# A change to a kernel

A Trainium2 kernel in raw Bass. Each change is traced through the code before it is run; then its result is given, and at the end why.

## The inputs

From the reference program:

~~~python
D_MODEL = 2048
BATCH = 1
SEQ = 256
DEPTH = 4
N_MIXERS = 4
N_SSD = (DEPTH + 3) // 4
N_FOX = (DEPTH + 2) // 4
N_MLA = (DEPTH + 1) // 4
N_S5 = DEPTH // 4
ALPHA = (2.0 * DEPTH) ** 0.25
BETA = (8.0 * DEPTH) ** -0.25
LN_EPS = 1e-5
RMS_EPS = 1e-6
Q_BLOCK = 128
SSD_EXPAND = 2
SSD_D_INNER = SSD_EXPAND * D_MODEL
SSD_HEADDIM = 64
SSD_HEADS = SSD_D_INNER // SSD_HEADDIM
SSD_GROUPS = 8
SSD_STATE = 128
SSD_CONV = 4
SSD_CHUNK = 128
SSD_CONV_DIM = SSD_D_INNER + 2 * SSD_GROUPS * SSD_STATE
SSD_IN_DIM = SSD_D_INNER + SSD_CONV_DIM + SSD_HEADS
DT_PROJ_SCALE = 0.1
FOX_HEADS = 16
FOX_HEAD_DIM = D_MODEL // FOX_HEADS
FOX_WIDTH = FOX_HEADS * FOX_HEAD_DIM
FOX_IN_DIM = 4 * FOX_WIDTH + FOX_HEADS
FGATE_PROJ_SCALE = 0.1
MLA_HEADS = 16
MLA_Q_RANK = 512
MLA_KV_RANK = 512
MLA_NOPE = 128
MLA_ROPE = 64
MLA_V = 128
MLA_WIDTH = MLA_HEADS * MLA_V
MLA_IN_DIM = MLA_Q_RANK + MLA_KV_RANK + MLA_ROPE + MLA_WIDTH
ROPE_BASE = 10000.0
S5_WIDTH = D_MODEL
S5_GROUP = 16
def setup_inputs(seed=0):
    out = dict(first_inputs(seed))
    for name, value in second_inputs(seed + 1).items():
        if name != "x":
            out[name + "_2"] = value
    return out
def setup_inputs(seed=0):
    import zlib
    import numpy as np
    out = dict(_drawn_inputs(seed))
    spreads = {}
    factors = {'ssd_conv_b': 5.59,
     'ssd_norm_w': 8.0,
     'mla_q_norm': 8.0,
     'mla_kv_norm': 8.0,
     's5_lambda_re': 64.0,
     's5_lambda_im': 64.0,
     's5_log_step': 64.0,
     's5_b_re': 64.0,
     's5_b_im': 64.0,
     's5_c_re': 64.0,
     's5_c_im': 64.0,
     's5_d': 6.666,
     's5_w_glu': 2.892,
     's5_b_glu': 8.0,
     'g_mix_2': 3.149,
     'diff_lambda_2': 4.531,
     'diff_subln_2': 5.566,
     'g_cross_2': 8.0,
     'g_mem_2': 8.0,
     'g_ffn_2': 4.094,
     'conv_b_2': 28.654,
     'g_final_2': 7.703}
    for name, (base, spread) in spreads.items():
        noise = np.random.default_rng([zlib.crc32(name.encode()), seed]).standard_normal(out[name].shape)
        drawn = base * np.exp(spread * noise) if base else spread * noise
        out[name] = jnp.asarray(drawn.astype(out[name].dtype))
    for name, factor in factors.items():
        out[name] = (out[name] * factor).astype(out[name].dtype)
    return out
~~~

## The kernel

This version passes the check below. Parts that the changes do not touch are left out, as marked.

~~~python
from contextlib import ExitStack
import numpy as np
import concourse.bass as bass
from concourse import mybir
F32 = mybir.dt.float32
F32R = mybir.dt.float32r
I32 = mybir.dt.int32
ACT = mybir.ActivationFunctionType
ALU = mybir.AluOpType
AX = mybir.AxisListType
P = 128
T = 256
TT = T // P
D = 2048
KC = D // P
N = 512
SLOT = 4 * N
RAWS = 2
PARTS = 4
LEAD = 3
# ... lines 21 to 24 left out
SSD_GROUPS, SSD_HEADS, SSD_INNER = 8, 64, 4096
# ... lines 26 to 29 left out
FOX_SLOT = SSD_GROUPS * 16 + 1
# ... lines 31 to 35 left out
FFN_SLOT = CROSS_SLOT + 8
SLOTS = FFN_SLOT + 11 * 12
def weight_stream(w):
    stream = np.zeros((SLOTS, P, SLOT), np.float32)
# ... lines 40 to 50 left out
    def columns(m, *ranges, rows=D):
        for r in range(0, rows, 4 * P):
            put(*[(m, r, 4, c, n) for c, n in ranges])
    def rows(m, r, k):
        for c in range(0, D, N):
            put((m, r, k, c, N))
    def narrow(m):
# ... lines 58 to 72 stand in the diff
            columns(w["fox_w_in"], *[(i * D + h * P, P) for i in range(4)])
            if h == 0:
                narrow(w["fox_w_in"][:, 4 * D:])
            if b and h == 4 * b + 1:
                rows(w["fox_w_out"], (b - 1) * N, 4)
    rows(w["fox_w_out"], 3 * N, 4)
# ... lines 79 to 120 left out
    for h in range(MIX_HEADS):
        q, step = mix_columns(h)
# ... lines 123 to 150 left out
C_ID, C_TRI, C_TRIQ, C_ONES = 0, 128, 256, 384
# ... lines 152 to 155 left out
C_NHALF = C_FREQ + 32
CONSTS = C_NHALF + 64
# ... lines 158 to 183 left out
def arrays(w):
# ... lines 185 to 188 left out
    con, hot, add = shape_constants()
# ... lines 190 to 221 left out
class At:
    def __init__(self, first, step=0, it=None):
        self.first, self.step, self.it = first, step, it
    def plus(self, k):
        return At(self.first + k, self.step, self.it)
    def half(self):
        assert self.step % 2 == 0
        return At(self.first // 2, self.step // 2, self.it)
    def times(self, k):
        return At(self.first * k, self.step * k, self.it)
    def value(self):
        return self.first if self.it is None else self.it * self.step + self.first
def wait(engine, sem, at, k=0):
    at = at.plus(k) if isinstance(at, At) else At(at + k)
    if at.it is not None:
        assert at.step + at.first > 0
        engine.wait_ge(sem, at.value())
    elif at.first > 0:
        engine.wait_ge(sem, at.first)
class Claims:
    def __init__(self):
        self.used, self.local, self.step, self.it = [0, 0], [0, 0], (0, 0), None
    def loop(self, it, step, start=1):
        self.it, self.step, self.local, self.start = it, step, [0, 0], start
    def end(self, iterations):
        assert self.local == list(self.step), self.local
        self.used = [u + iterations * s for u, s in zip(self.used, self.step)]
        self.loop(None, (0, 0))
    def claim(self, pair):
        if self.it is None:
            self.used[pair] += 1
            return At(self.used[pair] - 1)
        self.local[pair] += 1
        return At(self.used[pair] - self.start * self.step[pair] + self.local[pair] - 1, self.step[pair], self.it)
# ... lines 256 to 258 left out
def program(nc, a, keep):
    def sb(name, shape, dt=F32, within=keep):
        return within.enter_context(nc.sbuf_tensor(name, shape, dt))
    def sem(name):
        return keep.enter_context(nc.semaphore(name))
    acc = sb("acc", [P, TT, D])
    XH = sb("XH", [P, KC, T], F32R)
    XL = sb("XL", [P, KC, T], F32R)
    raw = sb("raw", [P, RAWS, SLOT])
# ... lines 268 to 271 left out
    con = sb("con", [P, CONSTS])
# ... lines 273 to 289 left out
    ident = con[:, C_ID:C_ID + P]
# ... lines 291 to 297 left out
    with ExitStack() as s:
        natbc = sb("natbc", [P, TT, 256], within=s)
        natx = sb("natx", [P, TT, N], within=s)
        natz = sb("natz", [P, TT, N], within=s)
# ... lines 302 to 313 left out
        acsg = sb("acsg", [P, TT, E8], within=s)
        acs = sb("acs", [P, TT, 64], within=s)
# ... lines 316 to 412 left out
    bank = [banks[:, i, :] for i in range(8)]
    pairs = [(bank[0], bank[1]), (bank[2], bank[3])]
    COPIES = 32
    acs_dram = nc.dram_tensor("acs_scratch", [SSD_HEADS, T], F32, kind="Internal").ap()
    cum_dram = nc.dram_tensor("cum_scratch", [FOX_HEADS, T], F32, kind="Internal").ap()
    rvec_dram = nc.dram_tensor("rvec_scratch", [COPIES, MIX_HEADS, N], F32, kind="Internal").ap()
    raw_loaded = [sem(f"raw_loaded{i}") for i in range(RAWS)]
    hi_ready = sem("hi_ready")
    lo_ready = sem("lo_ready")
# ... lines 422 to 427 stand in the diff
    xt_done = sem("xt_done")
    xh_ready = sem("xh_ready")
# ... lines 430 to 446 left out
    dt_ready = sem("dt_ready")
# ... lines 448 to 554 left out
    coT_done = sem("coT_done")
    coh_ready = sem("coh_ready")
    col_ready = sem("col_ready")
    fw_loaded = sem("fw_loaded")
    def slot_width(n):
        r = n.first + n.step - MIX_SLOT
        if not 0 <= r < CROSS_SLOT - MIX_SLOT:
            return SLOT
        return 4 * 384 if r < 8 or (r - 8) % 12 < 8 else 2 * N
    EARLY = {x + LEAD for x in (FOX_SLOT, MLA_SLOT, S5_SLOT, MIX_SLOT, CROSS_SLOT, FFN_SLOT)}
    def split_high(act, n, early=False):
        if n.it is None and (n.first >= SLOTS or (n.first in EARLY and not early)):
            return
        wait(act, raw_loaded[n.first % RAWS], n.half().times(16), 16)
        wait(act, slots_used, n, 1 - PARTS)
        at = slice(0, slot_width(n))
        nc.scalar.activation(WH[:, n.first % PARTS, at], raw[:, n.first % RAWS, at], ACT.Copy).then_inc(hi_ready, 1)
    def split_low(dve, n, early=False):
        if n.it is None and (n.first >= SLOTS or (n.first in EARLY and not early)):
            return
        wait(dve, hi_ready, n, 1)
        at = slice(0, slot_width(n))
        nc.vector.tensor_tensor(WL[:, n.first % PARTS, at], raw[:, n.first % RAWS, at],
                                WH[:, n.first % PARTS, at].bitcast(F32), ALU.subtract).then_inc(lo_ready, 1)
    def first_lows(pool, slot, r):
        pool.wait_ge(src_ready, 4 * (r - 1) + 2)
        for n in range(slot, slot + 2):
            pool.wait_ge(hi_ready, n + 1)
            pool.wait_ge(lo_ready, n)
# ... lines 584 to 588 left out
            ins.then_inc(lo_ready, 1)
    def products(pe, n, chunks, width, pair, first, last, xh=XH, xl=XL, k0=0, cols=None, done=True, only=None,
                 tts=range(TT)):
        wait(pe, lo_ready, n, 1)
        place = n.first % PARTS
        wh = WH[:, place, 0:chunks * width].rearrange("p (k n) -> p k n", k=chunks)
        wl = WL[:, place, 0:chunks * width].rearrange("p (k n) -> p k n", k=chunks)
        lo, hi = cols or (0, width)
        for k in only or range(chunks):
            for tt in tts:
                out = pairs[pair][tt][:, lo:hi]
                at = slice(tt * P, tt * P + P)
                start, stop = first and k == 0, last and k == chunks - 1
                nc.tensor.matmul(out, xh[:, k0 + k, at], wh[:, k, lo:hi], start=start, stop=False)
                nc.tensor.matmul(out, xh[:, k0 + k, at], wl[:, k, lo:hi], start=False, stop=False)
                ins = nc.tensor.matmul(out, xl[:, k0 + k, at], wh[:, k, lo:hi], start=False, stop=stop)
        if done:
            ins.then_inc(slots_used, 1)
    def products_across(pe, n, pair, s, ks=range(4)):
        wait(pe, lo_ready, n, 1)
# ... lines 609 to 621 left out
    def out_products_of(pe, claims, n, c, pair, chunks=4, first=0):
        wait(pe, free[pair], claims.claim(pair))
        products(pe, n.plus(c), chunks, N, pair, True, True, YH, YL, k0=first)
    def begin_half(pe, claims, slot, chunks, begun, c, upto):
        if begun[c] == 0 and c % 2 == 0:
            wait(pe, free[c // 2], claims.claim(c // 2))
        half_products(pe, At(slot + c), chunks, bank[c][:, :], 0, range(begun[c], upto))
        begun[c] = upto
    def last_products(pe, claims, slot, i, source, chunks=4, begun=(0, 0, 0, 0)):
        for tt in range(TT):
            for c in range(4):
                if c % 2 == 0 and (tt or not begun[c]):
                    wait(pe, free[c // 2], claims.claim(c // 2))
# ... lines 635 to 640 left out
    def half_products(pe, n, chunks, out, tt, ks):
        wait(pe, lo_ready, n, 1)
# ... lines 643 to 651 left out
    def first_products(pe, claims, n, width, pair, i, source):
        wait(pe, free[pair], claims.claim(pair))
        for s in range(2):
            pe.wait_ge(xl_ready, 8 * i + s + 1)
            products(pe, n.plus(s), 4, width, pair, s == 0, False, k0=4 * s, tts=(0,), done=False)
        turn_groups(pe, i, source, 4, 6)
        for s in range(2):
            pe.wait_ge(xl_ready, 8 * i + 4 + s + 1)
            products(pe, n.plus(s), 4, width, pair, s == 0, False, k0=4 * s, tts=(1,))
            turn_groups(pe, i, source, 6 + s, 7 + s)
        pe.wait_ge(xl_ready, 8 * i + 7)
        products(pe, n.plus(2), 4, width, pair, False, False, k0=8)
        pe.wait_ge(xl_ready, 8 * i + 8)
        products(pe, n.plus(3), 4, width, pair, False, True, k0=12)
    def add_half(dve, slot, tt, c):
# ... lines 667 to 673 left out
        if c % 2:
            ins.then_inc(free[c // 2], 1)
# ... lines 676 to 678 left out
    def add_out(dve, n, c, pair):
        wait(dve, slots_used, n, c + 1)
        for tt in range(TT):
            at = acc[:, tt, c * N:c * N + N]
            ins = nc.vector.tensor_tensor(at, at, pairs[pair][tt][:, :], ALU.add)
        ins.then_inc(free[pair], 1)
    def evacuate(act, dst, pair, n, width=N):
        wait(act, slots_used, n, 1)
        for tt in range(TT):
            ins = nc.scalar.activation(dst[:, tt, 0:width], pairs[pair][tt][:, 0:width], ACT.Copy)
        ins.then_inc(free[pair], 1)
# ... lines 690 to 694 left out
    def narrow_products(pe, n, out):
        wait(pe, lo_ready, n, 1)
        place = n.first % PARTS
        wh = WH[:, place, :].rearrange("p (k n) -> p k n", k=KC)
        wl = WL[:, place, :].rearrange("p (k n) -> p k n", k=KC)
        for k in range(KC):
            nc.tensor.matmul(out, wh[:, k, :], XH[:, k, :], start=k == 0, stop=False)
            nc.tensor.matmul(out, wl[:, k, :], XH[:, k, :], start=False, stop=False)
            ins = nc.tensor.matmul(out, wh[:, k, :], XL[:, k, :], start=False, stop=k == KC - 1)
        ins.then_inc(slots_used, 1)
    def turn_groups(pe, i, source, lo, hi):
        for q in range(lo, hi):
# ... lines 707 to 713 stand in the diff
            for k in range(4):
                ins = nc.tensor.transpose(bank[4 + q % 4][:, k * P:k * P + P],
                                          source[:, tt, (c + k) * P:(c + k + 1) * P], ident)
            ins.then_inc(xt_done, 1)
    def turn_high(act, i, lo=0, hi=8):
        for q in range(lo, hi):
            tt, c = q // 4, 4 * (q % 4)
            if i == 5:
                act.wait_ge(slots_used, CKV_SLOT + 2 * (q % 4) + 2)
            act.wait_ge(xt_done, 8 * i + q + 1)
            nc.scalar.activation(XH[:, c:c + 4, tt * P:tt * P + P],
                                 bank[4 + q % 4][:, :].rearrange("p (k t) -> p k t", k=4), ACT.Copy).then_inc(xh_ready, 1)
    def turn_low(dve, i, lo=0, hi=8):
        for q in range(lo, hi):
            tt, c = q // 4, 4 * (q % 4)
            dve.wait_ge(xh_ready, 8 * i + q + 1)
            at = (slice(None), slice(c, c + 4), slice(tt * P, tt * P + P))
            nc.vector.tensor_tensor(XL[at], bank[4 + q % 4][:, :].rearrange("p (k t) -> p k t", k=4),
                                    XH[at].bitcast(F32), ALU.subtract).then_inc(xl_ready, 1)
    def scale_residual(dve):
        for tt in range(TT):
            nc.vector.tensor_scalar(acc[:, tt, :], acc[:, tt, :], ALPHA, None, ALU.mult)
        dve.drain()
# ... lines 737 to 740 left out
        for tt in range(TT):
            nc.vector.bn_stats(stats[:, tt, c, :], source[:, tt, c * N:c * N + N])
    def last_out(dve, slot, i, norm, begun=False):
# ... lines 744 to 754 left out
        if i is not None:
            turn_low(dve, i, 2, 6)
            dve.wait_ge(lo_ready, slot + 3 + LEAD)
# ... lines 758 to 775 left out
    def aggregate(dve, tt, of=stats):
# ... lines 777 to 795 left out
        def norm(dve, tt, of=stats):
# ... lines 797 to 814 left out
        for tt in range(TT):
# ... lines 816 to 825 left out
    def load_norm(pool, r):
        if r > 1:
            pool.wait_ge(src_ready, 4 * (r - 1))
        pool.dma_start(gain[:, :], a["gains"][r - 1, :].partition_broadcast(P)).then_inc(norm_loaded, 16)
        if r in LAYER_NORMS:
            pool.dma_start(offs[:, :], a["ln_b"][LAYER_NORMS.index(r), :].partition_broadcast(P)).then_inc(norm_loaded, 16)
    def ssd_tensor(pe, claims):
# ... lines 833 to 846 left out
        def diagonal(g, c):
# ... lines 848 to 850 left out
                wait(pe, state_ready, g, 1)
            for e in range(E8):
# ... lines 853 to 881 stand in the diff
                    source = natx[:, tt, k * P:k * P + P] if k < 4 else natbc[:, tt, (k - 4) * P:(k - 3) * P]
                    ins = nc.tensor.transpose(bank[4 + k // 2][:, (k % 2) * T + tt * P:(k % 2) * T + tt * P + P],
# ... lines 884 to 890 stand in the diff
                    nc.tensor.transpose(bank[4 + tt][:, k * P:k * P + P], xc[:, k, tt * P:tt * P + P], ident)
            nc.tensor.transpose(bank[6][:, 0:P], xc[:, 4, 0:P], ident).then_inc(back_done, 1)
            for c in range(TT):
# ... lines 894 to 929 stand in the diff
            act.drain().then_inc(dt_rows, 1)
        def high_out(g):
            wait(act, yt_done, g, 1)
            for k in range(4):
                ins = nc.scalar.activation(YH[:, k, :], bank[6 + k // 2][:, (k % 2) * T:(k % 2) * T + T], ACT.Copy,
                                           scale=nwg(g, k))
            ins.then_inc(yh_ready, 1)
# ... lines 937 to 994 stand in the diff
    def nwg(g, k):
        if g.it is None:
            return nw[:, 4 * g.first + k:4 * g.first + k + 1]
        return nw[:, bass.ds(g.it * 4 + (4 * g.first + k), 1)]
    def ssd_vector(dve):
        dve.wait_ge(params_loaded, 16 * 5)
        nc.vector.tensor_scalar(hrow[:, :], hrow[:, :], 0.5, None, ALU.mult)
        def time_steps(n):
            wait(dve, slots_used, n, 1)
# ... lines 1004 to 1009 stand in the diff
            nc.vector.reciprocal(t4, acsT)
            nc.vector.scalar_tensor_tensor(acsT, acsT, -1.0, t2, ALU.add, ALU.subtract)
            dve.drain()
            nc.vector.tensor_tensor(acsT, acsT, t4, ALU.mult)
            dve.drain()
            nc.vector.tensor_tensor(t3, t3, acsT, ALU.subtract)
            dve.drain()
            nc.vector.scalar_tensor_tensor(t1, t1, 0.0, t3, ALU.max, ALU.add)
            dve.drain()
            nc.vector.tensor_scalar(dtaT, t1, hcol[:, 1:2], -1.0, ALU.mult, ALU.mult)
            nc.vector.tensor_scalar(dtT, t1, 0.5, None, ALU.mult)
            dve.drain()
            for c in range(TT):
                nc.vector.tensor_tensor_scan(acsT[:, c * P:c * P + P], ones[0:64, :], dtaT[:, c * P:c * P + P], 0.0,
                                             ALU.mult, ALU.add)
            dve.drain().then_inc(dt_asked, 1)
        def time_columns():
            dve.wait_ge(dt_turned, 1)
            for i, x in enumerate((dt, acs, ea)):
                ins = nc.vector.tensor_copy(x[:, :, :].rearrange("p t h -> p (t h)"), bank[6][:, i * P:i * P + P])
            ins.then_inc(dt_ready, 1)
            dve.drain()
        def heads(x, g, lo=0, n=E8):
            if g.it is None:
                return x[:, g.first * E8 + lo:g.first * E8 + lo + n]
            return x[:, bass.ds(g.it * E8 + (g.first * E8 + lo), n)]
# ... lines 1036 to 1046 left out
        def seg(g, k):
# ... lines 1048 to 1051 left out
            for e in range(4):
                h = 4 * half + e
                ins = nc.vector.tensor_scalar(decay[:, k % 2, e, :], arow[:, h, c * P:c * P + P],
                                              acsg[:, c, h:h + 1], 0.0, ALU.subtract, ALU.min)
            ins.then_inc(seg_ready, 1)
        def weighted(g, k):
            c, half = k // 2, k % 2
# ... lines 1059 to 1074 stand in the diff
                bc = slice(32 + g.first, 48, 8)
                nc.vector.tensor_copy(cwg[:, :, 4:6], cw[:, :, bc])
            else:
                xs = bass.ds(g.it * 4, 4)
# ... lines 1079 to 1090 stand in the diff
                    b = bank[4 + k // 2][:, (k % 2) * T:(k % 2) * T + T]
                    if j == 0:
                        ins = nc.vector.tensor_scalar(xc[:, k, :], b, cwg[:, 3, k:k + 1], cwg[:, 4, k:k + 1],
                                                      ALU.mult, ALU.add)
                    else:
# ... lines 1096 to 1111 stand in the diff
                                        wide(heads(dt[:, tt, :], g)), ALU.mult)
                nc.vector.tensor_tensor(by_head(dx[:, tt, :]), by_head(bank[4 + tt][:, :]),
                                        wide(heads(hrow[:, :], g)), ALU.mult)
            dve.drain()
            nc.vector.tensor_tensor(by_head(xdte[:, :]), by_head(xdt[:, 0, :]), wide(heads(ea[:, 0, :], g)),
                                    ALU.mult).then_inc(xdt_ready, 1)
            wait(dve, cb_done, g, 1)
# ... lines 1119 to 1149 stand in the diff
                                           natz[:, :, :].rearrange("p t n -> p (t n)"), ALU.add, ALU.mult)
            wait(dve, ydiag_done, g.times(2), 2)
            nc.vector.tensor_tensor(yn[:, 1, :], bank[5][:, :], dx[:, 1, :], ALU.add).then_inc(y_read, 1)
            wait(dve, yoff_done, g, 1)
            nc.vector.tensor_tensor(by_head(xdte[:, :]), by_head(bank[4][:, :]), wide(heads(ea[:, 1, :], g)),
# ... lines 1155 to 1158 left out
            nc.vector.tensor_tensor(yn[:, :, :], yn[:, :, :], natz[:, :, :], ALU.mult).then_inc(gated, 1)
            wait(dve, squared, g, 1)
            nc.vector.tensor_scalar(powin[:, 0:TT], ss[:, :], 1.0 / (4 * N), RMS_EPS, ALU.mult,
                                    ALU.add).then_inc(pow_asked, 1)
            wait(dve, pow_done, g, 1)
# ... lines 1164 to 1172 stand in the diff
    def load_decay_rows(pool, g):
        if g.it is None:
            rows = acs_dram[g.first * E8:g.first * E8 + E8, :]
        else:
            wait(pool, seg_ready, g.times(4))
            rows = acs_dram[bass.ds(g.times(E8).value(), E8), :]
        pool.dma_start(arow[:, :, :].rearrange("p h t -> p (h t)"),
                       rows.rearrange("h t -> (h t)").partition_broadcast(P)).then_inc(arow_loaded, 16)
    def ssd_pool(pool):
        pool.wait_ge(dt_rows, 1)
# ... lines 1183 to 1188 stand in the diff
        power(pool, At(SSD_GROUPS))
        served_pool[0] += SSD_GROUPS
# ... lines 1191 to 1212 left out
    def scores(pe, m, kind):
# ... lines 1214 to 1217 left out
        for c in range(2 if kind == "diff" else 1):
            rows = slice(64 * c, 64 * c + 64) if kind == "diff" else slice(0, P)
# ... lines 1220 to 1244 left out
        for tt in range(TT):
            ins = nc.tensor.transpose(bank[7][:, T + tt * P:T + tt * P + P], yh[:, tt, :], ident)
        ins.then_inc(headT_done, 1)
    def head_to_sbuf(act, m, p, pair, n, kind):
        wait(act, slots_used, n, 1)
        wait(act, head_ready, m, -1)
        for tt in range(TT):
            ins = nc.scalar.activation(nat[:, p, tt, 0:WIDTH[kind]], pairs[pair][tt][:, 0:WIDTH[kind]], ACT.Copy)
        ins.then_inc(free[pair], 1)
# ... lines 1254 to 1331 left out
        for tt in range(TT):
# ... lines 1333 to 1350 left out
        for tt in range(TT):
# ... lines 1352 to 1358 left out
    def fox_tensor(pe, claims):
# ... lines 1360 to 1368 left out
        def body(m, n, first):
            o = 0
            for h in range(4):
# ... lines 1372 to 1375 left out
                else:
                    wait(pe, free[pair], claims.claim(pair))
# ... lines 1378 to 1406 left out
    def last_heads_tensor(pe, claims, m, kind, slot, i, source, chunks=4, begun=None):
# ... lines 1408 to 1477 left out
    def fox_vector(dve):
        def forget_gates(n):
            dve.wait_ge(params_loaded, 16 * 6)
# ... lines 1481 to 1544 left out
    def mla_tensor(pe, claims):
        first_products(pe, claims, At(MLA_SLOT), N, 0, 2, acc)
        wait(pe, free[1], claims.claim(1))
# ... lines 1548 to 1551 left out
        wait(pe, free[1], claims.claim(1))
        products(pe, At(z), 4, N, 1, True, False)
        pe.wait_ge(kpe_rows, 1)
        for tt in range(TT):
# ... lines 1556 to 1569 left out
        for tt in range(TT):
# ... lines 1571 to 1575 left out
        def up_queries(n, pair):
            wait(pe, free[pair], claims.claim(pair))
# ... lines 1578 to 1598 left out
        def body(m, n):
# ... lines 1600 to 1604 left out
            wait(pe, free[1], claims.claim(1))
# ... lines 1606 to 1745 left out
    def mla_vector(dve):
        dve.wait_ge(params_loaded, 16 * 8)
# ... lines 1748 to 1751 left out
        for tt in range(TT):
# ... lines 1753 to 1890 left out
    def s5_tensor(pe, claims):
        def across(i, ks=range(4)):
            pair, s = BLOCK5[i]
            if s == 0 and ks[0] == 0:
                wait(pe, free[pair], claims.claim(pair))
# ... lines 1896 to 1964 left out
        def gate(j, i, pair):
            wait(pe, free[pair], claims.claim(pair))
# ... lines 1967 to 1979 left out
    def s5_scalar(act):
# ... lines 1981 to 2023 left out
        def keep_z(b):
            act.wait_ge(slots_used, n + 16 + 4 * b + 4)
            pair = b % 2
            nc.scalar.activation(z5[:, 4 * b:4 * b + 4, :].rearrange("p c t -> p (c t)"),
                                 banks[:, 2 * pair:2 * pair + 2, :].rearrange("p b n -> p (b n)"),
                                 ACT.Copy).then_inc(free[pair], 1)
# ... lines 2030 to 2037 left out
        stack(0, (1, 4), range(16)).then_inc(free[0], 1)
        for c in range(CHUNKS5):
# ... lines 2040 to 2048 left out
            if 2 <= c < 8:
# ... lines 2050 to 2052 left out
                else:
                    stack(b, (0, 4), range(8, 16)).then_inc(free[b % 2], 1)
# ... lines 2055 to 2076 left out
        def glu(j, pair, last):
            nc.scalar.activation(tz5[:, :, :], z5[:, 4 * j:4 * j + 4, :], ACT.Tanh, scale=0.5).then_inc(ztanh_ready, 1)
            act.wait_ge(slots_used, n + last + 1)
# ... lines 2080 to 2082 left out
            ins.then_inc(free[pair], 1)
            act.drain().then_inc(gtanh5_ready, 1)
        def high_gated(j, last):
            act.wait_ge(o5_ready, j + 1)
            if last:
                act.wait_ge(slots_used, n + last)
# ... lines 2089 to 2111 left out
    def s5_vector(dve):
# ... lines 2113 to 2190 left out
        dve.wait_ge(xt_done, 32)
# ... lines 2192 to 2255 left out
        for tt in range(TT):
# ... lines 2257 to 2356 left out
    def memory_tensor(pe, claims):
        for j in range(2):
            wait(pe, free[j], claims.claim(j))
# ... lines 2360 to 2366 left out
        wait(pe, free[1], claims.claim(1))
# ... lines 2368 to 2375 left out
    def memory_scalar(act):
# ... lines 2377 to 2389 left out
        ins.then_inc(free[1], 1)
        act.drain().then_inc(kT_ready, 1)
    def memory_vector(dve):
# ... lines 2393 to 2405 left out
        dve.wait_ge(xt_done, 40)
        for tt in range(TT):
# ... lines 2408 to 2415 left out
    def memory_pool(pool):
# ... lines 2417 to 2431 left out
        for q in range(0, P, COPIES):
            for lo, keys, first in ((0, P, 255), (P, T, 127)):
                rows = bass.AP(rvec_dram.tensor, first - q, [[MIX_HEADS * N - 1, COPIES], [N, MIX_HEADS], [1, keys]])
                pool.dma_start(toep[q:q + COPIES, :, lo:lo + keys], rows).then_inc(toep_loaded, 16)
        load_norm(pool, 7)
    def mix_tensor(pe, claims):
        def body(m, n, kind, before, first):
            for h in range(2):
# ... lines 2440 to 2442 left out
                wait(pe, free[h], claims.claim(h))
# ... lines 2444 to 2530 left out
    def cross_tensor(pe, claims):
# ... lines 2532 to 2553 left out
        wait(pe, free[1], claims.claim(1))
# ... lines 2555 to 2587 left out
    def cross_vector(dve):
# ... lines 2589 to 2607 left out
        for tt in range(TT):
# ... lines 2609 to 2611 left out
        ins.then_inc(free[1], 1)
# ... lines 2613 to 2620 left out
    def ffn_tensor(pe, claims):
# ... lines 2622 to 2630 left out
        def body(i, n, first):
            if first:
                first_products(pe, claims, n, N, 0, 7, src)
            else:
                wait(pe, free[0], claims.claim(0))
# ... lines 2636 to 2644 left out
            else:
                wait(pe, free[1], claims.claim(1))
# ... lines 2647 to 2650 left out
            if not first:
                for c in range(1, 4):
                    out_products_of(pe, claims, n.plus(4), c, 1 - c % 2)
                wait(pe, free[1], claims.claim(1))
# ... lines 2655 to 2694 left out
    def ffn_vector(dve):
# ... lines 2696 to 2745 left out
        with dve.Fori(1, FF_BLOCKS) as it:
            body(At(0, 1, it), At(FFN_SLOT - 4, 12, it), False)
        hidden(At(FF_BLOCKS - 1))
        low(At(FF_BLOCKS - 1))
        last_out(dve, SLOTS - 4, None, rms_norm(9, acc, src))
# ... lines 2751 to 2761 stand in the diff
        sp.wait_ge(lo_ready, SLOTS - RAWS)
        sp.dma_start(raw[:, (SLOTS - 1) % RAWS, :], a["stream"][SLOTS - 1]).then_inc(raw_loaded[(SLOTS - 1) % RAWS], 16)
        for tt in range(TT):
            sp.wait_ge(src_ready, 32 + 2 * tt + 2)
            sp.dma_start(a["y"][tt * P:tt * P + P, :], src[:, tt, :]).then_inc(out_stored, 16)
# ... lines 2767 to 2778 stand in the diff
        norm_powers(pool, FOX_SLOT, 1)
        load_norm(pool, 2)
# ... lines 2781 to 2788 left out
        pool.dma_start(angi[:, :], a["positions"]).then_inc(params_loaded, 16)
        pool.dma_start(latw[:, :], a["lat_w"].rearrange("o h -> (o h)").partition_broadcast(P)).then_inc(params_loaded, 16)
# ... lines 2791 to 2809 left out
        load_norm(pool, 8)
        norm_powers(pool, FFN_SLOT, 8)
        load_norm(pool, 9)
        pool.dma_start(fw[:, :, :], a["ff_taps"]).then_inc(fw_loaded, 16)
        norm_powers(pool)
    @block.scalar
    def _(act):
# ... lines 2817 to 2823 stand in the diff
        s5_scalar(act)
        memory_scalar(act)
        turn_high(act, 5, 0, 6)
        split_high(act, At(MIX_SLOT + LEAD), True)
        turn_high(act, 5, 6, 8)
# ... lines 2829 to 2831 left out
    @block.vector
    def _(dve):
# ... lines 2834 to 2842 stand in the diff
        fox_vector(dve)
        dve.wait_ge(xt_done, 24)
        scale_residual(dve)
# ... lines 2846 to 2856 left out
        claims = Claims()
# ... lines 2858 to 2870 left out
    data = arrays(inputs)
# ... lines 2872 to 2878 left out
~~~

## The check

Each version is built for the chip and then run in the instruction-level simulator with its race detector on. The run must end, and the outputs must be finite and agree with the reference within bounds. A version can fail by a data race, a semaphore race, a deadlock, NaN or inf, wrong values, a read of memory that it has not written, or a refusal by the build. The simulator fills memory that was never written with NaN and refuses most reads of bytes that still belong to an earlier tile. The race detector takes semaphore waits and drains, with what follows from them, as order. Queue order serves between TensorE's matmuls and transposes, except in the row-tile case below; on another engine it does not order a compute instruction's write after an earlier compute instruction's read, whatever the distance. It also counts as data races, when nothing orders them, two engines on one PSUM bank and 32-partition quadrant, reads included; two matmuls from different row tiles of one tiling mode into one bank and quadrant; and two Pool instructions in which different Q7 cores both read or both write the same 16 partitions, the cores being counted from each operand's start partition. A wait on an engine's compute instruction covers its earlier compute instructions. Most reads of SBUF or PSUM bytes last written under another tensor's name are refused, padding included.

## Change 1, to the kernel above

~~~diff
--- before.py
+++ after.py
@@ -58,15 +58,18 @@
         stream[at[0]].reshape(P, KC, P)[:, :, :m.shape[1]] = m.reshape(KC, P, -1).transpose(1, 0, 2)
         at[0] += 1
     g = w["ssd_w_in"]
-    for i in range(SSD_GROUPS + 1):
-        if i < SSD_GROUPS:
-            columns(g, (8192 + i * P, P), (9216 + i * P, P))
-            if i == 0:
-                narrow(g[:, 10240:])
-            columns(g, (4096 + i * N, N))
-            columns(g, (i * N, N))
+    def shared(i):
+        columns(g, (8192 + i * P, P), (9216 + i * P, P))
+    shared(0)
+    narrow(g[:, 10240:])
+    for i in range(SSD_GROUPS):
+        columns(g, (4096 + i * N, N))
+        columns(g, (i * N, N))
         if i:
             rows(w["ssd_w_out"], (i - 1) * N, 4)
+        if i + 1 < SSD_GROUPS:
+            shared(i + 1)
+    rows(w["ssd_w_out"], (SSD_GROUPS - 1) * N, 4)
     assert at[0] == FOX_SLOT
     for b in range(5):
         for h in range(4 * b, min(4 * b + 4, FOX_HEADS)):
@@ -422,6 +425,7 @@
     slots_used = sem("slots_used")
     free = [sem("pair0_free"), sem("pair1_free")]
     params_loaded = sem("params_loaded")
+    ident_loaded = sem("ident_loaded")
     x_loaded = [sem(f"x_loaded{tt}") for tt in range(TT)]
     norm_loaded = sem("norm_loaded")
     src_ready = sem("src_ready")
@@ -707,7 +711,7 @@
             tt, c = q // 4, 4 * (q % 4)
             if i == 0:
                 pe.wait_ge(x_loaded[tt], 16)
-                pe.wait_ge(params_loaded, 80)
+                pe.wait_ge(ident_loaded, 16)
             else:
                 pe.wait_ge(src_ready, 4 * turn_after[i] + 2 * tt + c // 8 + 1)
             wait(pe, xl_ready, 8 * i + q - 3)
@@ -853,29 +857,21 @@
                 ins = nc.tensor.matmul(bank[4 + c][:, e * 64:e * 64 + 64], em[:, c, e, :],
                                        xdt[:, c, e * 64:e * 64 + 64], start=True, stop=True)
             ins.then_inc(ydiag_done, 1)
-        def group(g, n, first):
-            if first:
-                first_products(pe, claims, n, 256, 0, 0, acc)
-            else:
-                wait(pe, free[0], claims.claim(0))
-                for s in range(4):
-                    products(pe, n.plus(s), 4, 256, 0, s == 0, s == 3, k0=4 * s)
-            if first:
-                narrow_products(pe, n.plus(4), bank[7][:, 0:T])
-                n = n.plus(1)
-            else:
+        def group(g, n, first, last):
+            if not first:
                 turn_out(g.plus(-1))
             wait(pe, free[1], claims.claim(1))
             for s in range(4):
-                products(pe, n.plus(4 + s), 4, N, 1, s == 0, s == 3, k0=4 * s)
+                products(pe, n.plus(s), 4, N, 1, s == 0, s == 3, k0=4 * s)
             if first:
                 turn_rows()
-                pe.wait_ge(dt_ready, 1)
             wait(pe, free[0], claims.claim(0))
-            products(pe, n.plus(8), 4, N, 0, True, False)
+            products(pe, n.plus(4), 4, N, 0, True, False)
             wait(pe, nat_ready, g.times(2), 1)
             wait(pe, y_read, g.times(3))
-            if not first:
+            if first:
+                pe.wait_ge(dt_ready, 1)
+            else:
                 wait(pe, yl_ready, g)
             for k in range(6):
                 for tt in range(TT):
@@ -884,7 +880,7 @@
                                               source, ident)
             ins.then_inc(turned, 1)
             for s in range(1, 4):
-                products(pe, n.plus(8 + s), 4, N, 0, False, s == 3, k0=4 * s)
+                products(pe, n.plus(4 + s), 4, N, 0, False, s == 3, k0=4 * s)
             wait(pe, x_silu, g, 1)
             for tt in range(TT):
                 for k in range(4):
@@ -894,36 +890,47 @@
                 ins = nc.tensor.matmul(bank[7][:, c * P:c * P + P], xc[:, 4, c * P:c * P + P],
                                        xc[:, 5, c * P:c * P + P], start=True, stop=True)
             ins.then_inc(cb_done, 1)
-            o = n.plus(12)
-            if not first:
-                out_products_of(pe, claims, o, 0, 1)
-            if not first:
-                out_products_of(pe, claims, o, 1, 0)
-            if not first:
-                out_products_of(pe, claims, o, 2, 1)
+            o = n.plus(8)
+            if first:
+                wait(pe, free[1], claims.claim(1))
+            for c in range(3):
+                if first:
+                    products(pe, o.plus(c), 4, 256, 1, c == 0, False, k0=4 * c)
+                else:
+                    out_products_of(pe, claims, o, c, 1 - c % 2)
             diagonal(g, 0)
             wait(pe, bnat_ready, g, 1)
             nc.tensor.matmul(bank[5][:, :], bnat[:, :], xdte[:, :], start=True, stop=True).then_inc(state_done, 1)
-            if not first:
+            if first:
+                products(pe, o.plus(3), 4, 256, 1, False, True, k0=12)
+            else:
                 out_products_of(pe, claims, o, 3, 0)
             diagonal(g, 1)
             wait(pe, y_read, g.times(3), 1)
             nc.tensor.matmul(bank[4][:, :], xc[:, 5, P:T], state[:, :], start=True, stop=True).then_inc(yoff_done, 1)
-        group(At(0), At(0), True)
-        with pe.Fori(1, SSD_GROUPS) as it:
+            if not first and not last:
+                wait(pe, free[0], claims.claim(0))
+                for s in range(4):
+                    products(pe, n.plus(12 + s), 4, 256, 0, s == 0, s == 3, k0=4 * s)
+        first_products(pe, claims, At(0), 256, 0, 0, acc)
+        narrow_products(pe, At(4), bank[7][:, 0:T])
+        group(At(0), At(5), True, False)
+        with pe.Fori(1, SSD_GROUPS - 1) as it:
             claims.loop(it, (4, 3))
-            group(At(0, 1, it), At(-3, 16, it), False)
-            claims.end(SSD_GROUPS - 1)
+            group(At(0, 1, it), At(1, 16, it), False, False)
+            claims.end(SSD_GROUPS - 2)
+        group(At(SSD_GROUPS - 1), At(1 + 16 * (SSD_GROUPS - 1)), False, True)
         turn_out(At(SSD_GROUPS - 1))
         wait(pe, yl_ready, SSD_GROUPS)
         last_products(pe, claims, FOX_SLOT - 4, 1, acc)
     def ssd_scalar(act):
-        def time_steps():
+        def time_steps_one():
             act.wait_ge(dt_asked, 1)
             nc.scalar.activation(t2, t2, ACT.Exp, scale=-1.0)
             nc.scalar.activation(hcol[:, 1:2], hcol[:, 1:2], ACT.Exp)
             act.drain()
             nc.scalar.activation(t3, t2, ACT.Ln, bias=1.0).then_inc(dt_exp, 1)
+        def time_steps_two():
             act.wait_ge(dt_asked, 2)
             nc.scalar.activation(eaT[:, 0:P], acsT[:, 0:P], ACT.Exp, scale=-1.0, bias=acsT[:, P - 1:P])
             nc.scalar.activation(eaT[:, P:T], acsT[:, P:T], ACT.Exp)
@@ -937,58 +944,63 @@
         def exps(g, k):
             wait(act, seg_ready, g.times(4), k + 1)
             nc.scalar.activation(decay[:, k % 2, :, :], decay[:, k % 2, :, :], ACT.Exp).then_inc(decay_ready, 1)
-        def group(g, n, first):
+        def group(g, n, first, last):
+            if not first:
+                high_out(g.plus(-1))
             for s in range(4):
                 split_high(act, n.plus(s + LEAD))
             wait(act, gated, g)
-            evacuate(act, natbc, 0, n.plus(3), 256)
-            if first:
-                time_steps()
-                split_high(act, n.plus(4 + LEAD))
-                n = n.plus(1)
-            else:
-                high_out(g.plus(-1))
-            for s in range(4, 8):
-                split_high(act, n.plus(s + LEAD))
-            evacuate(act, natx, 1, n.plus(7))
+            evacuate(act, natx, 1, n.plus(3))
             act.drain().then_inc(nat_ready, 1)
-            for s in range(8, 10):
+            for s in range(4, 6):
                 split_high(act, n.plus(s + LEAD))
             wait(act, conv_ready, g, 1)
             wait(act, ydiag_done, g.times(2))
             nc.scalar.activation(em[:, :, :, :].rearrange("p c e t -> p (c e t)")[:, 0:6 * T],
                                  xc[:, :, :].rearrange("p k t -> p (k t)"), ACT.Tanh, scale=0.5).then_inc(tanh_ready, 1)
-            split_high(act, n.plus(10 + LEAD))
+            split_high(act, n.plus(6 + LEAD))
             wait(act, back_done, g, 1)
             wait(act, state_done, g)
             nc.scalar.activation(bnat[:, :], bank[6][:, 0:P], ACT.Copy).then_inc(bnat_ready, 1)
-            split_high(act, n.plus(11 + LEAD))
+            split_high(act, n.plus(7 + LEAD))
             wait(act, normed, g)
-            evacuate(act, natz, 0, n.plus(11))
+            evacuate(act, natz, 0, n.plus(7))
             exps(g, 0)
-            if not first:
-                split_high(act, n.plus(12 + LEAD))
+            split_high(act, n.plus(8 + LEAD))
             act.drain()
             nc.scalar.activation(tz[:, :, :], natz[:, :, :], ACT.Tanh, scale=0.5).then_inc(nat_ready, 1)
             exps(g, 1)
-            if not first:
-                split_high(act, n.plus(13 + LEAD))
+            split_high(act, n.plus(9 + LEAD))
             exps(g, 2)
-            if not first:
-                split_high(act, n.plus(14 + LEAD))
+            split_high(act, n.plus(10 + LEAD))
             wait(act, state_done, g, 1)
             wait(act, yoff_done, g)
             nc.scalar.activation(state[:, :], bank[5][:, :], ACT.Copy, scale=0.25).then_inc(state_ready, 1)
             exps(g, 3)
-            if not first:
-                split_high(act, n.plus(15 + LEAD))
+            split_high(act, n.plus(11 + LEAD))
+            if first:
+                evacuate(act, natbc, 1, n.plus(11), 256)
+            elif not last:
+                split_high(act, n.plus(12 + LEAD))
             wait(act, gated, g, 1)
             for tt in range(TT):
                 ins = nc.scalar.activation(tz[:, tt, :], yn[:, tt, :], ACT.Square, accum_out=ss[:, tt:tt + 1])
             act.drain().then_inc(squared, 1)
-        group(At(0), At(0), True)
-        with act.Fori(1, SSD_GROUPS) as it:
-            group(At(0, 1, it), At(-3, 16, it), False)
+            if not first and not last:
+                for s in range(13, 16):
+                    split_high(act, n.plus(s + LEAD))
+                evacuate(act, natbc, 0, n.plus(15), 256)
+        for s in range(1, 3):
+            split_high(act, At(s + LEAD))
+        evacuate(act, natbc, 0, At(3), 256)
+        split_high(act, At(3 + LEAD))
+        time_steps_one()
+        split_high(act, At(4 + LEAD))
+        time_steps_two()
+        group(At(0), At(5), True, False)
+        with act.Fori(1, SSD_GROUPS - 1) as it:
+            group(At(0, 1, it), At(1, 16, it), False, False)
+        group(At(SSD_GROUPS - 1), At(1 + 16 * (SSD_GROUPS - 1)), False, True)
         wait(act, slots_used, FOX_SLOT - 4)
         high_out(At(SSD_GROUPS - 1))
         last_splits(act, FOX_SLOT - 4, 1)
@@ -1004,6 +1016,8 @@
             nc.vector.tensor_scalar(t1, bank[7][0:64, 0:T], hcol[:, 0:1], None, ALU.add)
             dve.drain()
             nc.vector.scalar_tensor_tensor(t2, t1, -1.0, t1, ALU.mult, ALU.max).then_inc(dt_asked, 1)
+            split_low(dve, At(3 + LEAD))
+            split_low(dve, At(4 + LEAD))
             dve.wait_ge(dt_exp, 1)
             nc.vector.tensor_scalar(acsT, t2, 1.0, None, ALU.add)
             dve.drain()
@@ -1059,16 +1073,8 @@
             wait(dve, decay_ready, g.times(4), k + 1)
             nc.vector.tensor_tensor(em[:, c, 4 * half:4 * half + 4, :], decay[:, k % 2, :, :],
                                     cbm[:, c:c + 1, :].to_broadcast([P, 4, P]), ALU.mult).then_inc(m_ready, 1)
-        def group(g, n, first):
-            for s in range(4):
-                split_low(dve, n.plus(s + LEAD))
-            if first:
-                time_steps(n.plus(4))
-                for s in range(4, 9):
-                    split_low(dve, n.plus(s + LEAD))
-                n = n.plus(1)
-                time_columns()
-            else:
+        def group(g, n, first, last):
+            if not first:
                 low_out(g.plus(-1))
             if g.it is None:
                 xs = slice(4 * g.first, 4 * g.first + 4)
@@ -1079,12 +1085,20 @@
                 for j in range(2):
                     nc.vector.tensor_copy(cwg[:, :, 4 + j:5 + j], cw[:, :, bass.ds(g.it + (32 + 8 * j), 1)])
             nc.vector.tensor_copy(cwg[:, :, 0:4], cw[:, :, xs])
-            for c in range(TT):
-                nc.vector.tensor_copy(acsg[:, c, :], heads(acs[:, c, :], g))
+            if not first:
+                for c in range(TT):
+                    nc.vector.tensor_copy(acsg[:, c, :], heads(acs[:, c, :], g))
+            for s in range(2):
+                split_low(dve, n.plus(s + LEAD))
             if first:
-                dve.drain()
-            for s in range(4, 4 if first else 8):
+                time_columns()
+                for c in range(TT):
+                    nc.vector.tensor_copy(acsg[:, c, :], heads(acs[:, c, :], g))
+            for s in range(2, 4):
                 split_low(dve, n.plus(s + LEAD))
+            if first:
+                dve.wait_ge(xt_done, 8)
+                scale_residual(dve)
             wait(dve, turned, g, 1)
             for j in range(4):
                 for k in range(6):
@@ -1096,16 +1110,16 @@
                         ins = nc.vector.scalar_tensor_tensor(xc[:, k, j:T], b[:, 0:T - j], cwg[:, 3 - j, k:k + 1],
                                                              xc[:, k, j:T], ALU.mult, ALU.add)
                 if j == 1:
-                    split_low(dve, n.plus(8 + LEAD))
+                    split_low(dve, n.plus(4 + LEAD))
                 if j < 3:
                     dve.drain()
             ins.then_inc(conv_ready, 1)
-            split_low(dve, n.plus(9 + LEAD))
+            split_low(dve, n.plus(5 + LEAD))
             wait(dve, tanh_ready, g, 1)
             flat = xc[:, :, :].rearrange("p k t -> p (k t)")
             nc.vector.scalar_tensor_tensor(flat, em[:, :, :, :].rearrange("p c e t -> p (c e t)")[:, 0:6 * T], 1.0,
                                            flat, ALU.add, ALU.mult).then_inc(x_silu, 1)
-            split_low(dve, n.plus(10 + LEAD))
+            split_low(dve, n.plus(6 + LEAD))
             wait(dve, back_done, g, 1)
             for tt in range(TT):
                 nc.vector.tensor_tensor(by_head(xdt[:, tt, :]), by_head(bank[4 + tt][:, :]),
@@ -1119,31 +1133,31 @@
             nc.vector.tensor_tensor(cbm[:, :, :], bank[7][:, 0:T].rearrange("p (c t) -> p c t", c=TT),
                                     triq.unsqueeze(1).to_broadcast([P, TT, P]), ALU.mult).then_inc(cb_ready, 1)
             seg(g, 0)
-            split_low(dve, n.plus(11 + LEAD))
+            split_low(dve, n.plus(7 + LEAD))
             weighted(g, 0)
-            o = n.plus(12)
-            if not first:
-                split_low(dve, n.plus(12 + LEAD))
+            o = n.plus(8)
+            split_low(dve, n.plus(8 + LEAD))
             seg(g, 1)
             if not first:
                 add_out(dve, o, 0, 1)
             weighted(g, 1)
-            if not first:
-                split_low(dve, n.plus(13 + LEAD))
+            split_low(dve, n.plus(9 + LEAD))
             seg(g, 2)
             if not first:
                 add_out(dve, o, 1, 0)
             weighted(g, 2)
+            split_low(dve, n.plus(10 + LEAD))
             if not first:
-                split_low(dve, n.plus(14 + LEAD))
                 add_out(dve, o, 2, 1)
             wait(dve, ydiag_done, g.times(2), 1)
             nc.vector.tensor_tensor(yn[:, 0, :], bank[4][:, :], dx[:, 0, :], ALU.add).then_inc(y_read, 1)
             seg(g, 3)
             weighted(g, 3)
+            split_low(dve, n.plus(11 + LEAD))
             if not first:
-                split_low(dve, n.plus(15 + LEAD))
                 add_out(dve, o, 3, 0)
+                if not last:
+                    split_low(dve, n.plus(12 + LEAD))
             wait(dve, nat_ready, g.times(2), 2)
             nc.vector.scalar_tensor_tensor(natz[:, :, :].rearrange("p t n -> p (t n)"),
                                            tz[:, :, :].rearrange("p t n -> p (t n)"), 1.0,
@@ -1164,9 +1178,16 @@
             for tt in range(TT):
                 ins = nc.vector.tensor_scalar(yn[:, tt, :], yn[:, tt, :], powout[:, tt:tt + 1], 0.5, ALU.mult, ALU.mult)
             ins.then_inc(normed, 1)
-        group(At(0), At(0), True)
-        with dve.Fori(1, SSD_GROUPS) as it:
-            group(At(0, 1, it), At(-3, 16, it), False)
+            if not first and not last:
+                for s in range(13, 16):
+                    split_low(dve, n.plus(s + LEAD))
+        for s in range(1, 3):
+            split_low(dve, At(s + LEAD))
+        time_steps(At(4))
+        group(At(0), At(5), True, False)
+        with dve.Fori(1, SSD_GROUPS - 1) as it:
+            group(At(0, 1, it), At(1, 16, it), False, False)
+        group(At(SSD_GROUPS - 1), At(1 + 16 * (SSD_GROUPS - 1)), False, True)
         low_out(At(SSD_GROUPS - 1))
         asked["pow"] += SSD_GROUPS
         last_out(dve, FOX_SLOT - 4, 1, layer_norm(1))
@@ -1183,6 +1204,7 @@
         pool.dma_start(acs_dram, acsT).then_inc(acs_stored, 16)
         pool.wait_ge(acs_stored, 16)
         load_decay_rows(pool, At(0))
+        load_norm(pool, 1)
         with pool.Fori(1, SSD_GROUPS) as it:
             load_decay_rows(pool, At(0, 1, it))
             power(pool, At(0, 1, it))
@@ -2751,11 +2773,18 @@
     block = keep.enter_context(nc.Block())
     @block.sync
     def _(sp):
-        for tt in range(TT):
+        def load_x(tt):
             sp.dma_start(acc[:, tt, :], a["x"][tt * P:tt * P + P, :]).then_inc(x_loaded[tt], 16)
-        for s in range(RAWS):
-            sp.dma_start(raw[:, s, :], a["stream"][s]).then_inc(raw_loaded[s], 16)
-        with sp.Fori(1, SLOTS // RAWS) as it:
+        def load_shared(n):
+            sp.dma_start(raw[:, n % RAWS, 0:SLOT // 2], a["stream"][n, :, 0:SLOT // 2]).then_inc(raw_loaded[n % RAWS], 16)
+        load_x(0)
+        for n in range(RAWS):
+            load_shared(n)
+        load_x(1)
+        for n in range(RAWS, 2 * RAWS):
+            sp.wait_ge(lo_ready, n - RAWS + 1)
+            load_shared(n)
+        with sp.Fori(2, SLOTS // RAWS) as it:
             for s in range(RAWS):
                 sp.wait_ge(lo_ready, it * RAWS + (s + 1 - RAWS))
                 sp.dma_start(raw[:, s, :], a["stream"][bass.ds(it * RAWS + s, 1), :, :].rearrange("s p n -> (s p) n")).then_inc(raw_loaded[s], 16)
@@ -2767,12 +2796,13 @@
         sp.wait_ge(out_stored, 32)
     @block.gpsimd
     def _(pool):
-        pool.dma_start(con[:, :], a["con"]).then_inc(params_loaded, 16)
+        pool.dma_start(ident, a["con"][:, C_ID:C_ID + P]).then_inc(ident_loaded, 16)
+        pool.wait_ge(x_loaded[1], 16)
+        pool.dma_start(con[:, C_TRI:CONSTS], a["con"][:, C_TRI:CONSTS]).then_inc(params_loaded, 16)
         pool.dma_start(hrow[:, :], a["ssd_rows"].rearrange("o h -> (o h)").partition_broadcast(P)).then_inc(params_loaded, 16)
         pool.dma_start(hcol[:, :], a["ssd_cols"]).then_inc(params_loaded, 16)
         pool.dma_start(cw[:, :, :], a["ssd_taps"]).then_inc(params_loaded, 16)
         pool.dma_start(nw[:, :], a["ssd_norm"]).then_inc(params_loaded, 16)
-        load_norm(pool, 1)
         pool.wait_ge(params_loaded, 80)
         ssd_pool(pool)
         pool.dma_start(fcol[:, :], a["fox_bias"]).then_inc(params_loaded, 16)
@@ -2817,7 +2847,9 @@
         turn_high(act, 0, 0, 4)
         for n in range(LEAD):
             split_high(act, At(n))
-        turn_high(act, 0, 4, 8)
+        turn_high(act, 0, 4, 6)
+        split_high(act, At(LEAD))
+        turn_high(act, 0, 6, 8)
         ssd_scalar(act)
         fox_scalar(act)
         mla_scalar(act)
@@ -2834,9 +2866,9 @@
         turn_low(dve, 0, 0, 4)
         for n in range(LEAD):
             split_low(dve, At(n))
-        turn_low(dve, 0, 4, 8)
-        dve.wait_ge(xt_done, 8)
-        scale_residual(dve)
+        turn_low(dve, 0, 4, 6)
+        split_low(dve, At(LEAD))
+        turn_low(dve, 0, 6, 8)
         ssd_vector(dve)
         dve.wait_ge(xt_done, 16)
         scale_residual(dve)
~~~

### Trace

1. Hunks in order.
- weight_stream: the SSD slots become shared(0), narrow, then per group x, z, out rows of the previous group, shared of the next group, then the last out rows.
- A new semaphore `ident_loaded`; turn_groups for i == 0 waits on it instead of `params_loaded` 80.
- ssd_tensor: shared products move to the end of the preceding group (pair 1 in group 0, pair 0 later). Group 0 and group 7 are peeled and the loop runs 1..6.
- ssd_scalar: same order, with time_steps split in two and natbc evacuated one group early.
- ssd_vector: splits moved, time_columns and scale_residual moved into group 0.
- ssd_pool: load_norm(1) moved after the first decay rows.
- sync: x and the first four slots interleaved; slots 0 to 3 load only `0:SLOT // 2` of `raw`; the Fori starts at 2.
- gpsimd: `con` loaded in two parts, the second after x_loaded[1].
- scalar and vector entry: slot 3 split between turns 5 and 6.

2. Slot numbers. shared(0) takes 0-3, narrow 4, group 0 x 5-8, z 9-12, shared(1) 13-16. Group 1 has n = 1 + 16 = 17: x 17-20, z 21-24, out 25-28, shared(2) 29-32. Group 7 has n = 113: x 113-116, z 117-120, out 121-124; the last rows take 125-128. FOX_SLOT is 8*16 + 1 = 129, so `FOX_SLOT - 4` = 125 agrees. In the kernel, n, n+4, n+8 and n+12 match these.

3. Split order on ScalarE. Entry: 0, 1, 2, then 3. ssd_scalar: 4, 5, then 6 (`At(3 + LEAD)`), then 7. Group 0 with n = 5: s = 0..11 gives 8..19. Group 1: n + 3 = 20 up to n + 15 + 3 = 35. Group 2: n = 33, first is 36. Group 7: 116..127, after which last_splits at 125 continues at 128 as the old loop did (old n = 109, 109 + 15 + 3 = 127). VectorE goes 0..3, 4, 5, 6 and 7 inside time_steps, then 8 onward: the same sequence, so the hi_ready and lo_ready counts match.

4. Deadlock at the start? ScalarE split 6 needs slots_used 3 and 7 needs 4; those come from first_products. time_steps_one waits dt_asked 1, which VectorE raises after slots_used 5; slot 4 needs lo_ready 5, raised by the first split in ssd_vector. VectorE then does split 7, needing hi_ready 8, which ScalarE gives after time_steps_one; `dt_asked` 1 already stood. No cycle.

5. Group 0 waits. VectorE split 8 and 9 come before time_columns; split_high 9 needs slots_used 6, i.e. slot 5, which TensorE does before turn_rows. Slot 9 needs lo_ready 10, met before time_columns. dt_ready is still waited before banks 4 to 6 are overwritten by the transposes, so bank 6's read is ordered. Slot 16 needs lo_ready 17, raised by `split_low(dve, n.plus(8 + LEAD))` after weighted 0. split_high 19 needs slots_used 16, i.e. slot 15, done before diagonal 0. All advance.

6. Claims. Per middle group, pair 0: z, out 1, out 3, shared = 4; pair 1: x, out 0, out 2 = 3. That equals `claims.loop(it, (4, 3))`. Frees: natz, add_out 1 and 3, natbc; natx, add_out 0 and 2. In group 0 pair 1 is claimed for shared and freed by `evacuate(act, natbc, 1, n.plus(11), 256)`.

7. natbc and YH reuse. natbc for g+1 is written after ScalarE has waited conv_ready for g, which follows `turned`; the transposes' reads are done. high_out(g-1) at the head of group g overwrites YH read by slots n+8..n+11 of the previous group; the wait for slot n+15 of that group covers them. The peeled last group follows a middle group, so the same wait precedes it.

8. Constants. `ident` is columns 0:128, and `con[:, C_TRI:CONSTS]` starts at 128; together they cover con. params_loaded still gets five DMAs, 80. load_norm(1) raises norm_loaded only and has no wait for r = 1. scale_residual still follows xt_done 8.

9. Now the half loads. `sp.dma_start(raw[:, n % RAWS, 0:SLOT // 2], a["stream"][n, :, 0:SLOT // 2])`. SLOT = 4*512 = 2048, so slots 0 to 3 write columns 0..1023 of raw. The products use 4 chunks of 256 = 1024 columns, so TensorE needs no more. But who else reads raw? `split_high` reads `raw[:, n.first % RAWS, at]` with `at = slice(0, slot_width(n))`. For At(0): r = 0 + 0 - MIX_SLOT, negative, hence `return SLOT`. The read is 0..2047.

10. Who writes columns 1024..2047 before that? The first full load into raw[:, 0] is slot 4 (it = 2, s = 0), which waits lo_ready 4 + (0 + 1 - 2) = 3, so it follows the splits of slots 0 and 2. raw[:, 1] is full only at slot 5, after slot 3's split (lo_ready 4). The printed starts of the sync and gpsimd blocks hold no memset of raw, and ScalarE and VectorE begin with the turns. slot_width is untouched by the diff. Lines of the allocation are left out, but `raw` is allocated in `keep` under its own name and no printed line fills it.

11. So the very first `nc.scalar.activation(WH[...], raw[...])` for slot 0 reads 1024 columns per partition that nothing has written. The simulator holds NaN there. Were that read let through, the copy would put NaN in WH columns 1024..2047 and split_low would then subtract NaN into WL from the same bytes of raw. Do these reach an output? products for slots 0 to 3 slices `0:chunks * width` = 0:1024, and slot 4 lands in WH place 0 with a full load, so values would stay finite. The failing act is the read itself.

12. Weighing. Order, counts, claims and buffer reuse hold in the printed lines. The fault certain on every schedule is the split of slots 0 to 3 over the full 2048 columns of a half-loaded raw. It is met at the first split, before anything else could go wrong. It is expected to show as a read of never-written memory; a report of NaN on the way is the nearest alternative, while wrong outputs are unlikely.

Verdict before the run: it reads memory that it has not written, or goes out of bounds (chance of passing: 6 in 100).

### Result

The version read memory that it had not written, or went out of bounds.

~~~text
RuntimeError: Attempt to read data for sbuf tensor raw (id: 9) accessed memory that's partially uninitialized
~~~

## Trying a fix

Steps 9 to 11 found this: the tensor `raw` of the message is half filled for slots 0 to 3, while `slot_width` returns `SLOT`. Narrowing it for those slots keeps the half loads and mends `split_high` and `split_low` together.

~~~diff
--- before.py
+++ after.py
@@ -562,4 +562,6 @@
     fw_loaded = sem("fw_loaded")
     def slot_width(n):
+        if n.it is None and n.first < 2 * RAWS:
+            return SLOT // 2
         r = n.first + n.step - MIX_SLOT
         if not 0 <= r < CROSS_SLOT - MIX_SLOT:
~~~

Both splits now read columns 0 to 1023 of `raw`, the ones that the half loads write, and the products of slots 0 to 3 take 4 * 256 = 1024 columns. Slot 4 and later keep their full width, and the test on `n.it` leaves looped slots alone. No count or wait changes. What remains is the reordered schedule, never run past the first split, where a race or deadlock in unprinted lines could show; the printed order looks sound. Chance of passing: 83 in 100.

The patched version passed the check.

The pass confirms that the full-width split of half-loaded slots was the fault and that the reordered schedule, first run past that split here, holds in the simulator; the patched version was not run on a chip. The patch cures the fault: the unwritten columns are no longer read. It adds no order and keeps the half loads. Slot 4 and later keep the width that `slot_width` gave them before, which for the mix slots is less than `SLOT`, so "full width" was too broad. Widening `load_shared` would also serve, but would give those loads up.

## Why change 1 failed

The deciding rule comes from the check: most reads of memory that was never written are refused, this `ACT.Copy` of `raw` among them, whether or not a later product uses the bytes. Before the change the full-row load `raw[:, s, :]` protected the same splits.

By the code, a chip running the failing version would copy leftover bytes into columns of `WH` and `WL` that no product of those slots reads, and slot 4 rewrites place 0 in full.

The trace in hindsight. The forecast before the run was right, and for the real cause. Steps 9 and 10 decided it.

Step 1 is false on one point: `time_columns` did not move into group 0, since the old `group` already called it under `if first`; it only moved to another place there. Step 12 goes too far in saying that the first split comes before anything else could go wrong: `turn_high(act, 0, 0, 4)` runs ahead of it on ScalarE and depends on transposes that use the new `ident_loaded` wait. The waits of step 10 recount correctly: 2 * 2 + (0 + 1 - 2) = 3 for slot 4, and 4 for slot 5.

The numbers of steps 2 to 6 hold: slots 125 to 128 before FOX_SLOT 129, splits 8 to 19 in group 0, claims of 4 and 3 in a middle group.

The first result settles step 10's doubt about an unseen fill of `raw`. Step 5 rests partly on `turn_rows`, which is left out; the patched version's pass bears out its conclusion that all advance.

To carry over. When a change narrows a load into a staging buffer, check the width that every reader of that buffer takes, not only the width that the final consumer uses. Check the first trips above all, before any full-width load has filled the rest.
